# A change to a kernel

A Trainium2 kernel in raw Bass. Each change is traced through the code before it is run; then its result is given, and at the end why.

## The inputs

From the reference program:

~~~python
D_MODEL = 1024
BATCH = 1
SEQ = 256
DEPTH = 1
DEC_BATCH = 8
DEC_SEQ = 1
PAST_LEN = 2048
PAGE_SIZE = 128
HEAD_DIM = 64
N_HEADS = D_MODEL // HEAD_DIM
H_SB = N_HEADS // 2
H_DIL = N_HEADS - H_SB
D_SB = H_SB * HEAD_DIM
D_DIL = H_DIL * HEAD_DIM
ROT_DIM = HEAD_DIM // 4
ROPE_THETA = 500000.0
DILATED_PATTERNS = ((128, 1), (512, 4), (2048, 16))
WIN_MAX = max(w for w, _ in DILATED_PATTERNS)
Q_BLOCK = 128
SB_BIAS_INIT = -6.0
PEER_HEADS = 8
PEER_N_KEYS = 128
PEER_N_EXPERTS = PEER_N_KEYS * PEER_N_KEYS
PEER_D_KEY = 256
PEER_TOPK = 16
TOK_BLOCK = 128
NORM_EPS = 1e-6
kernel_name = "hymba_stickbreak_dilated_peer_step"
_drawn_inputs = setup_inputs
def setup_inputs(seed: int = 0) -> dict:
    key = jax.random.key(seed)
    ks = jax.random.split(key, 24)
    n_pages = PAST_LEN // PAGE_SIZE
    n_used = DEC_BATCH * n_pages
    n_phys = n_used + max(1, n_used // 4)
    buf = min(WIN_MAX, PAST_LEN)
    d_in = 3 * D_SB + 3 * D_DIL
    def nrm(k, shape, scale=1.0):
        return scale * jax.random.normal(k, shape, jnp.float32)
    page_table = jax.random.permutation(ks[0], n_phys)[:n_used].reshape(DEC_BATCH, n_pages).astype(jnp.int32)
    return {
        "x_prompt": nrm(ks[1], (BATCH, SEQ, D_MODEL)),
        "x_sample": nrm(ks[2], (DEC_BATCH, DEC_SEQ, D_MODEL)),
        "cache_sb_k": nrm(ks[3], (DEPTH, n_phys, PAGE_SIZE, H_SB, HEAD_DIM)),
        "cache_sb_v": nrm(ks[4], (DEPTH, n_phys, PAGE_SIZE, H_SB, HEAD_DIM)),
        "cache_dil_k": nrm(ks[5], (DEPTH, DEC_BATCH, buf, H_DIL, HEAD_DIM)),
        "cache_dil_v": nrm(ks[6], (DEPTH, DEC_BATCH, buf, H_DIL, HEAD_DIM)),
        "page_table": page_table,
        "c_prompt": nrm(ks[7], (BATCH, D_MODEL)),
        "c_sample": nrm(ks[8], (DEC_BATCH, D_MODEL)),
        "w_ada": nrm(ks[9], (DEPTH, D_MODEL, 6 * D_MODEL), 0.5 * D_MODEL ** -0.5),
        "b_ada": nrm(ks[10], (DEPTH, 6 * D_MODEL), 0.02),
        "norm_mix": 1.0 + nrm(ks[11], (DEPTH, D_MODEL), 0.02),
        "w_in": nrm(ks[12], (DEPTH, D_MODEL, d_in), D_MODEL ** -0.5),
        "sb_bias": SB_BIAS_INIT + nrm(ks[22], (DEPTH, H_SB), 0.1),
        "norm_out_sb": 1.0 + nrm(ks[13], (DEPTH, D_SB), 0.02),
        "norm_out_dil": 1.0 + nrm(ks[14], (DEPTH, D_DIL), 0.02),
        "w_out": nrm(ks[15], (DEPTH, D_MODEL, D_MODEL), D_MODEL ** -0.5),
        "norm_ffn": 1.0 + nrm(ks[16], (DEPTH, D_MODEL), 0.02),
        "w_peer_q": nrm(ks[17], (DEPTH, D_MODEL, PEER_HEADS * PEER_D_KEY), D_MODEL ** -0.5),
        "peer_sub_keys": nrm(ks[18], (DEPTH, PEER_HEADS, 2, PEER_N_KEYS, PEER_D_KEY // 2), (PEER_D_KEY // 2) ** -0.5),
        "peer_u": nrm(ks[19], (DEPTH, PEER_N_EXPERTS, D_MODEL), D_MODEL ** -0.5),
        "peer_v": nrm(ks[20], (DEPTH, PEER_N_EXPERTS, D_MODEL), PEER_HEADS ** -0.5),
        "norm_final": 1.0 + nrm(ks[21], (D_MODEL,), 0.02),
    }
def setup_inputs(seed=0):
    import zlib
    import numpy as np
    out = dict(_drawn_inputs(seed))
    spreads = {}
    factors = {'norm_mix': 2.949,
     'norm_out_sb': 8.0,
     'norm_out_dil': 8.0,
     'norm_ffn': 7.263,
     'norm_final': 2.753}
    for name, (base, spread) in spreads.items():
        noise = np.random.default_rng([zlib.crc32(name.encode()), seed]).standard_normal(out[name].shape)
        drawn = base * np.exp(spread * noise) if base else spread * noise
        out[name] = __import__('jax').numpy.asarray(drawn.astype(out[name].dtype))
    for name, factor in factors.items():
        out[name] = (out[name] * factor).astype(out[name].dtype)
    return out
~~~

## The kernel

This version passes the check below. Parts that the changes do not touch are left out, as marked.

~~~python
from contextlib import ExitStack
import numpy as np
import concourse.bass as bass
from concourse import mybir
F32 = mybir.dt.float32
I32 = mybir.dt.int32
U32 = mybir.dt.uint32
ALU = mybir.AluOpType
ACT = mybir.ActivationFunctionType
AX = mybir.AxisListType.X
P = 128
D = 1024
KC = D // P
SEQ = 256
NB = 8
NTOK = SEQ + NB
HD = 64
NH = 8
DG = NH * HD
NPG = 16
# ... lines 21 to 23 left out
ADA_CH, QKV_CH, OUT_CH, PQ_CH = 6 * D // WC, 6 * DG // WC, D // WC, 2 * D // WC
QA, KA, VA, QB_, KB_, VB_ = (DG * n for n in range(6))
CHUNKS = ADA_CH + QKV_CH + OUT_CH + PQ_CH
KVP = 2
KVS = 4
CPB = NPG // KVP
TOPK = 16
NKEY = 128
NSLOT = 8
# ... lines 33 to 38 stand in the diff
SCALE = HD ** -0.5
LOWEST = -3.0e38
MASKED = -1.0e30
# ... lines 42 to 48 stand in the diff
def constants():
    c = np.zeros((P, NCONST), np.float32)
    def put(name, a):
        at, n = _CONST[name]
        c[:a.shape[0], at:at + n] = a.reshape(a.shape[0], n)
    p, f = np.arange(P)[:, None], np.arange(P)[None, :]
    put("ident", (p == f).astype(np.float32))
    put("tri", (p >= f).astype(np.float32))
    put("ones", np.ones((P, P), np.float32))
    put("later", (p < f).astype(np.float32))
    def count(d):
        d = np.asarray(d)
        return sum(((d >= 0) & (d <= w) & (d % s == 0)).astype(np.float32) for w, s in ((128, 1), (512, 4), (2048, 16)))
    cnt = np.concatenate([count(p - f), count(P + p - f), count(p - f)], 1)
    put("cnt", cnt)
    put("dbias", np.where(cnt > 0, 0.0, MASKED).astype(np.float32))
    far = np.full(P, -1)
    mid, long = far.copy(), far.copy()
    mid[:DIL_ROWS] = 512 - 4 * np.arange(DIL_ROWS)
    mid[DIL_ROWS] = 0
    long[:DIL_ROWS] = 2048 - 16 * np.arange(DIL_ROWS)
    scnt = np.tile(count(np.concatenate([P - np.arange(P), mid, long])), (NB * NH, 1))
    put("scnt", scnt)
    put("sbias", np.where(scnt > 0, 0.0, MASKED).astype(np.float32))
    inv = np.float32(500000.0) ** (-np.arange(8, dtype=np.float32) / np.float32(8))
    pos = np.concatenate([np.arange(SEQ), np.full(P, PAST)]).astype(np.float32)
    ang = (pos[:, None] * inv[None, :]).astype(np.float32)
    rope = np.concatenate([np.cos(ang), np.sin(ang)], 1).reshape(3, P, 16).transpose(1, 0, 2)
# ... lines 77 to 84 stand in the diff
    def __init__(self, sem, base=0):
        self.sem, self.base, self.n = sem, base, 0
    def inc(self, instruction):
        instruction.then_inc(self.sem, 1)
# ... lines 89 to 93 left out
def build(nc, A):
    ctx = ExitStack()
    with ctx:
        def sb(name, shape, dt=F32):
            return ctx.enter_context(nc.sbuf_tensor(name, shape, dt))
        def sem(name):
            return ctx.enter_context(nc.semaphore(name))
        const = sb("const", [P, NCONST])
        def cst(name):
            at, n = _CONST[name]
            return const[:, at:at + n]
        ident, tri, ones, later = cst("ident"), cst("tri"), cst("ones"), cst("later")
        m_rows = sb("m_rows", [9, 4, D])
        m_all = sb("m_all", [P, 4, D])
        x = sb("x", [P, 3, D])
        H = sb("H", [P, 3, D])
        HT = sb("HT", [P, KC * NTOK])
        QKV = sb("QKV", [P, 3, 6 * DG])
        R = sb("R", [P, NSLOT, 2 * D])
        Z = sb("Z", [P, 3, NPG * NB * NH])
        nffn = sb("nffn", [9, D])
        b24 = sb("b24", [ADA_CH, WC])
        zd = sb("zd", [P, 3, NB * NH])
        zrow = sb("zrow", [NB * NH, 384])
        pd = sb("pd", [P, 3, NB * NH])
        cT = sb("cT", [P, KC, 9])
        bsel = sb("bsel", [ADA_CH, 2, 9])
        sbb = sb("sbb", [P, NH])
        gcol = sb("gcol", [P, KC])
        pages = sb("pages", [1, NB * NPG], I32)
        stat = sb("stat", [P, 32])
        ast = sb("ast", [P, 2, NPG, NH])
        selst = sb("selst", [NH, 2, NB])
        msk = sb("msk", [NH, DG])
        gall = sb("gall", [P, UNITS, TOPK])
        idx = sb("idx", [P, UNITS, TOPK], I32)
        idst = sb("idst", [P, 2, TOPK], I32)
        gst = sb("gst", [P, TOPK])
        dots = sb("dots", [P, TOPK])
        gel = sb("gel", [P, TOPK])
        wgt = sb("wgt", [P, TOPK])
        diag = sb("diag", [P, 4, P])
        hT = HT[:, :].rearrange("p (c n) -> p c n", c=KC)
        Rf = R[:, :, :].rearrange("p s n -> p (s n)")
        W = [R[:, s, :].rearrange("p (c n) -> p c n", c=KC) for s in range(WSLOTS)]
# ... lines 139 to 141 left out
        DK = [m_flat[:, s * 3 * DG:(s + 1) * 3 * DG].rearrange("p (g n) -> p g n", g=3) for s in range(2)]
        DV = [R[:, 6 + s, 0:3 * DG].rearrange("p (g n) -> p g n", g=3) for s in range(2)]
        subk = R[:, WSLOTS, :].rearrange("p (g n) -> p g n", g=16)
        QB = Rf[:, 6 * 2048:8 * 2048].rearrange("p (b n) -> p b n", b=NB)
        z4 = Z[:, 0, :].rearrange("p (g b h) -> p g b h", g=NPG, b=NB)
        z1, zt, zl = Z[:, 0, :], Z[:, 1, :], Z[:, 2, :]
        cwork = [Z[0:9, n, :] for n in range(3)]
        Hf = H[:, :, :].rearrange("p t n -> p (t n)")
        aw = [Hf[:, n * 768:(n + 1) * 768].rearrange("p (j n) -> p j n", j=2) for n in range(3)]
        stq = Hf[:, 2304:2560].rearrange("p (t n) -> p t n", t=2)
        stk = Hf[:, 2560:2816].rearrange("p (t n) -> p t n", t=2)
        qk = HT[:, 0:512]
        pT = HT[:, 512:1280].rearrange("p (j n) -> p j n", j=2)
        Qf = QKV[:, :, :].rearrange("p t n -> p (t n)")
# ... lines 156 to 162 stand in the diff
        tsm = tw[:, 1536:2048]
        tv = [tsm[:, 0:16], tsm[:, 16:32]]
        tif = [tsm[:, 32:48], tsm[:, 48:64]]
        cv, ctop_d, ctop_e = tsm[:, 64:80], tsm[:, 80:96], tsm[:, 96:112]
        eidf, row_f, col_f, e1f, e2f = (tsm[:, 112 + 16 * n:128 + 16 * n] for n in range(5))
        tst = tsm[:, 200:204]
        tiu = [sb("tiu0", [P, TOPK], U32), sb("tiu1", [P, TOPK], U32)]
        ciu = sb("ciu", [P, TOPK], U32)
        cint = sb("cint", [P, 2, TOPK], U32)
        ps = ctx.enter_context(nc.psum_tensor("ps", [P, 8, 512], F32))
        names = """c9_in c_in x_in small_in w_used sel_ready ada_mm ada_ev bc_mm bc_ev cs_ready cT_mm cT_ev m1_ready
          h_ssq h_rt h_ready hT_mm hT_ev qkv_ev qb_mm qb_ev k_used rot_done new_out kv_out z_l z_abs z_suf
          z_s z_e zz_a dk_used qd_mm qd_ev dT_mm dm_ready de_ready dp_ready dU_mm pd_ev rots st_ready t_mm t_ev
          sc_mm s_l s_t s_L s_mm s_a s_e s_am o_mm o_ev d_zm d_e d_p d_tr d_pT d_o d_oe ast_ready v_used
          msk_ready oA_mm vd_used pdst_ready mskd_ready oB_mm mg_ready mg_mm mg_ev out_ev m2_ready bc2_mm
          bc2_ev pq_mm pq_ev score_mm score_ev top_done id_st g_st dot_done gel_done w_done diag_done
          e_used ff_ready f_rt y_ready y_out hr_mm hr_ev dve act
          kst dst sbs dis tks subk_in z_v topsm tope fin_in""".split()
        s = {n: sem(n) for n in names}
        w_ready = [sem(f"w_ready{n}") for n in range(WSLOTS)]
        k_ready = [sem(f"k_ready{n}") for n in range(KVS)]
        v_ready = [sem(f"v_ready{n}") for n in range(KVS)]
        dk_ready = [sem(f"dk_ready{n}") for n in range(2)]
        dv_ready = [sem(f"dv_ready{n}") for n in range(2)]
# ... lines 187 to 189 left out
        DILS = ((0, P, bass.ds(PAST - P, P)), (1, DIL_ROWS, bass.ds(PAST - 512, DIL_ROWS, step=4)),
                (2, DIL_ROWS, bass.ds(0, DIL_ROWS, step=16)))
# ... lines 192 to 199 left out
        def window_rows(eng, to, b, slot, src, new, ready):
            rows = src[bass.ds(b, 1), :].rearrange("a (r n) -> (a r) n", n=DG)
            for g, n, sel in DILS:
                eng.dma_start(to[slot][0:n, g, :], rows[sel, :]).then_inc(ready[slot], 16)
            eng.dma_start(to[slot][DIL_ROWS:DIL_ROWS + 1, 1, :],
                          new[bass.ds(b, 1), (PAST - 1) * DG:]).then_inc(ready[slot], 16)
        @block.sync
        def _(sp):
            sp.dma_start(cwork[0], A["c9"]).then_inc(s["c9_in"], 16)
            sp.dma_start(const[:, :], A["consts"]).then_inc(s["c_in"], 16)
            sp.dma_start(cwork[2], A["norm_mix"].to_broadcast([9, D])).then_inc(s["c_in"], 16)
            sp.dma_start(b24[:, :], A["b_ada"]).then_inc(s["c_in"], 16)
            for t in range(3):
                sp.dma_start(x[0:TP[t], t, :], A["x"][t * P:t * P + TP[t], :]).then_inc(s["x_in"], 16)
            sp.dma_start(nffn[:, :], A["norm_ffn"].to_broadcast([9, D])).then_inc(s["small_in"], 16)
            sp.dma_start(sbb[:, :], A["sb_bias"].to_broadcast([P, NH])).then_inc(s["small_in"], 16)
            sp.dma_start(gcol[:, :], A["g_out"]).then_inc(s["small_in"], 16)
            sp.dma_start(pages[:, :], A["pages"]).then_inc(s["small_in"], 16)
            sp.wait_ge(s["small_in"], 64)
            def page_chunk(b, c, cache, ready, waits):
                for sm, v in waits:
                    sp.wait_ge(sm, v)
                for g in range(KVP):
                    page = sp.value_load(pages[0:1, bass.ds(b * NPG + c * KVP + g, 1)], min_val=0, max_val=cache.shape[0] - 1)
                    sp.dma_start(KV[c % KVS][:, g, :],
                                 cache[bass.ds(page, 1)].rearrange("a p n -> (a p) n")).then_inc(ready[c % KVS], 16)
# ... lines 226 to 248 left out
            for name, col in (("sb_k", KA), ("sb_v", VA), ("dil_k", KB_), ("dil_v", VB_)):
                for t in range(2):
                    sp.dma_start(A[name + "_p"][t * P:(t + 1) * P, :], QKV[:, t, col:col + DG]).then_inc(s["kv_out"], 16)
            for name, col in (("sb_k_n", KA), ("sb_v_n", VA)):
                sp.dma_start(A[name], QKV[0:NB, 2, col:col + DG]).then_inc(s["kv_out"], 16)
# ... lines 254 to 277 left out
            sp.dma_start(subk, A["subk"].rearrange("p (g n) -> p g n", g=16)).then_inc(s["subk_in"], 16)
# ... lines 279 to 281 left out
            sp.dma_start(m_all[:, SHIFT2, :], A["norm_final"].to_broadcast([P, D])).then_inc(s["fin_in"], 16)
            for n, (t, dst) in enumerate(((0, A["y_p"][0:P, :]), (1, A["y_p"][P:SEQ, :]), (2, A["y_s"]))):
                sp.wait_ge(s["y_ready"], n + 1)
                sp.dma_start(dst, H[0:TP[t], t, :]).then_inc(s["y_out"], 16)
# ... lines 286 to 288 left out
            sp.wait_ge(s["y_out"], 48)
        @block.gpsimd
        def _(pool):
            for k in range(WSLOTS):
                pool.dma_start(R[:, k, :], A["wts"][k]).then_inc(w_ready[k], 16)
# ... lines 294 to 302 left out
            for t in range(3):
# ... lines 304 to 311 left out
                for out, a, b in ((rot[0], x1, cos), (rot[1], x2, sin), (rot[2], x2, cos), (rot[3], x1, sin)):
                    last = pool.tensor_tensor(out, a, b, ALU.mult)
# ... lines 314 to 316 left out
                pool.tensor_tensor(x2, rot[2], rot[3], ALU.add).then_inc(s["rot_done"], 1)
            pool.wait_ge(s["rot_done"], 6)
            pool.dma_start(A["dil_k_s"][:, (PAST - 1) * DG:], QKV[0:NB, 2, KB_:KB_ + DG]).then_inc(s["new_out"], 16)
            pool.dma_start(A["dil_v_s"][:, (PAST - 1) * DG:], QKV[0:NB, 2, VB_:VB_ + DG]).then_inc(s["new_out"], 16)
# ... lines 321 to 323 left out
            for b in range(2):
                window_rows(pool, DK, b, b, A["dil_k"], A["dil_k_s"], dk_ready)
            weight_rounds(9, 10)
            with pool.Fori(1, NB // 2) as i:
                for j in range(2):
                    pool.wait_ge(s["dk_used"], i * 2 + (j - 1))
                    window_rows(pool, DK, i * 2 + j, j, A["dil_k"], A["dil_k_s"], dk_ready)
            weight_rounds(10, CHUNKS // WSLOTS)
            def head_rows(i, par, first):
                pool.wait_ge(s["top_done"], i + 1)
                pool.tensor_copy(idst[:, par, :], idx[:, bass.ds(i, 1), :].rearrange("p a n -> p (a n)")
                                 ).then_inc(s["id_st"], 1)
                wait_apart(pool, s["id_st"], i + 1)
                for k in range(TOPK):
                    if first and row_slot(k) < WSLOTS:
                        pool.wait_ge(s["w_used"], CHUNKS - WSLOTS + row_slot(k) + 1)
                    elif first and row_slot(k) == WSLOTS:
                        pool.wait_ge(s["score_mm"], UNITS)
                    if not (first and k < NSLOT):
                        wait_apart(pool, s["e_used"], i * TOPK + (k - NSLOT + 1))
                    pool.indirect_dma_start(
                        out=R[:, row_slot(k), :], out_offset=None, in_=A["uv"],
                        in_offset=bass.IndirectOffsetOnAxis(ap=idst[:, par, k:k + 1], axis=0),
                    ).then_inc(e_ready[k % NSLOT], 16)
            head_rows(0, 0, True)
            head_rows(1, 1, False)
            with pool.Fori(1, NH) as i:
# ... lines 351 to 363 stand in the diff
            def w_round(r, k):
                pe.wait_ge(w_ready[k], r * 16 + 16)
            pe.wait_ge(s["c_in"], 48)
            pe.wait_ge(s["cs_ready"], 1)
# ... lines 368 to 379 left out
            def spread_rows(order, n, banks, mm, ev):
                for m, slot in enumerate(q for q in order for _ in range(2)):
                    if m >= len(banks):
                        pe.wait_ge(ev, n + m - len(banks) + 1)
                    pe.matmul(ps[:, banks[m % len(banks)], :], ident[0:9, 8:9].to_broadcast([9, P]),
                              m_rows[:, slot, (m % 2) * 512:(m % 2 + 1) * 512], start=True, stop=True).then_inc(mm, 1)
            def turn_tile(n0, t, banks, ready, mm):
                pe.wait_ge(ready, n0 + t + 1)
                if t < 2:
                    for half, bank in enumerate(banks):
                        for c in range(4):
                            last = pe.transpose(ps[:, bank, c * P:(c + 1) * P],
                                                H[:, t, (4 * half + c) * P:(4 * half + c + 1) * P], ident)
                        last.then_inc(mm, 1)
                else:
                    for c in range(KC):
                        last = pe.transpose(ps[:, banks[0], c * NB:(c + 1) * NB], H[0:NB, t, c * P:(c + 1) * P],
# ... lines 397 to 599 left out
            def query_group(r, k, j, first):
# ... lines 601 to 605 left out
                for c in range(KC):
                    last = pe.matmul(ps[:, j, 0:NTOK], W[k][:, c, j * P:(j + 1) * P], hT[:, c, :],
                                     start=(c == 0), stop=(c == KC - 1))
                last.then_inc(s["w_used"] if j else s["pq_mm"], 1)
            def score_group(r, k, j, first):
# ... lines 611 to 614 left out
                for t in range(2):
                    last = pe.matmul(ps[:, 2 + j, t * P:(t + 1) * P], eq[:, j, t * P:(t + 1) * P],
                                     subk[:, bass.ds(m, 1), :].rearrange("p a n -> p (a n)"), start=True, stop=True)
# ... lines 618 to 624 left out
            pq_round(0, True)
            with pe.Fori(1, 2) as r:
                pq_round(r, False)
            pe.wait_ge(s["pq_ev"], 16)
# ... lines 629 to 639 stand in the diff
                for q in range(2):
                    pe.matmul(ps[:, banks + q, :], zeroP, H[:, t, q * 512:(q + 1) * 512], start=True, stop=False,
                              skip_group_check=True)
                with pe.Fori(0, NH) as h:
                    for k in range(TOPK):
                        pe.wait_ge(s["diag_done"], h * TOPK + (t * 128 + k + 1))
                        for q in range(2):
                            last = pe.matmul(ps[:, banks + q, :], diag[:, k % 4, :],
                                             R[:, row_slot(k), D + q * 512:D + (q + 1) * 512],
                                             start=False, stop=False, skip_group_check=True)
                        last.then_inc(s["e_used"], 1)
            zeroP = tw[:, 2048:2048 + P]
            pe.wait_ge(s["z_v"], 1)
            experts(0, 4)
# ... lines 654 to 665 stand in the diff
            act.wait_ge(s["c9_in"], 16)
            act.activation(cwork[1], cwork[0], ACT.Exp, scale=-1.0).then_inc(s["act"], 1)
            act.wait_ge(s["cT_mm"], 1)
            act.activation(cT[:, :, :], ps[:, 7, 0:72].rearrange("p (c n) -> p c n", c=KC), ACT.Copy
                           ).then_inc(s["cT_ev"], 1)
            def stage_sel(a, k):
                act.activation(bsel[:, k % 2, :], ident[0:ADA_CH, bass.ds(a, 1)].to_broadcast([ADA_CH, 9]), ACT.Copy
                               ).then_inc(s["sel_ready"], 1)
            def ada_ev(r, sel, k, slot, bank):
                a = (r + sel) * WSLOTS + k
                act.wait_ge(s["ada_mm"], a + 1)
                act.activation(m_rows[:, bass.ds(slot, 1), k * WC:(k + 1) * WC].rearrange("p a n -> p (a n)"),
                               ps[0:9, bank + k % 2, 0:WC], ACT.Copy).then_inc(s["ada_ev"], 1)
# ... lines 679 to 686 left out
            def spread_ev(order, n, banks, mm, ev):
                for m, slot in enumerate(q for q in order for _ in range(2)):
                    act.wait_ge(mm, n + m + 1)
                    act.activation(m_all[:, slot, (m % 2) * 512:(m % 2 + 1) * 512], ps[:, banks[m % len(banks)], :],
                                   ACT.Copy).then_inc(ev, 1)
            spread_ev((SHIFT1, SCALE1), 0, (4, 5, 6, 7), s["bc_mm"], s["bc_ev"])
            def turn_ev(n0, mm, ev):
                for n in range(5):
                    act.wait_ge(mm, n0 + n + 1)
                    if n < 4:
                        t, half = divmod(n, 2)
                        act.activation(hT[:, 4 * half:4 * half + 4, t * P:(t + 1) * P],
                                       ps[:, n, :].rearrange("p (c n) -> p c n", c=4), ACT.Copy).then_inc(ev, 1)
                    else:
                        act.activation(hT[:, :, SEQ:NTOK], ps[:, 4, 0:64].rearrange("p (c n) -> p c n", c=KC), ACT.Copy
# ... lines 702 to 712 left out
            def queries_ev(mm, ev):
                for b in range(NB):
                    act.wait_ge(mm, b + 1)
                    act.activation(QB[:, b, :], ps[:, 4 + b % 4, :], ACT.Copy).then_inc(ev, 1)
# ... lines 717 to 720 left out
            def stage_pair(g, colq, colk):
                act.activation(stq, QKV[:, 0:2, bass.ds(colq + g * P, P)], ACT.Copy)
                act.activation(stk, QKV[:, 0:2, bass.ds(colk + g * P, P)], ACT.Copy).then_inc(s["st_ready"], 1)
            def turned_pair(i):
                act.wait_ge(s["t_mm"], i + 1)
                act.activation(qk, ps[:, 0, :], ACT.Copy).then_inc(s["t_ev"], 1)
# ... lines 727 to 750 left out
            def stage_b(i, j, first, src, ready, used):
# ... lines 752 to 754 left out
                act.activation(selst[:, j, :], cst("unit8")[0:NH, bass.ds(i * NB, NB)], ACT.Copy).then_inc(ready, 1)
# ... lines 756 to 763 left out
            def dilated_turned(g):
                act.wait_ge(s["d_tr"], g + 1)
                act.activation(pT, ps[:, 1:3, 0:384], ACT.Copy).then_inc(s["d_pT"], 1)
# ... lines 767 to 794 left out
            act.activation(zrow[:, :], zrow[:, :], ACT.Exp, bias=stat[0:64, 9:10], scale=SCALE).then_inc(s["de_ready"], 1)
            stage_b(NB - 1, 1, False, zsrc, s["ast_ready"], s["oA_mm"])
            act.wait_ge(s["dU_mm"], 1)
            act.activation(pd[:, :, :], ps[:, 2, 0:192].rearrange("p (g n) -> p g n", g=3), ACT.Copy).then_inc(s["pd_ev"], 1)
            act.wait_ge(s["ff_ready"], 1)
            act.activation(stat[:, 4:8], stat[:, 10:14], ACT.Sqrt).then_inc(s["f_rt"], 1)
# ... lines 801 to 808 left out
            act.wait_ge(s["ff_ready"], 2)
            act.activation(stat[0:NB, 8:10], stat[0:NB, 14:16], ACT.Sqrt).then_inc(s["f_rt"], 1)
            spread_ev((SHIFT2, SCALE2, GATE2), 2, (4, 5, 6, 7), s["bc2_mm"], s["bc2_ev"])
# ... lines 812 to 814 left out
            def pq_ev(r, k, first):
                for j in range(2):
                    m = r * 8 + (2 * k + j)
                    if j == 0:
                        act.wait_ge(s["pq_mm"], r * 4 + (k + 1))
                    else:
# ... lines 821 to 828 stand in the diff
                    h = r * 4 + k
                    act.wait_ge(s["score_mm"], m + 1)
                    act.activation(S[:, bass.ds(h, 2, step=NH), j, :],
                                   ps[:, 2 + j, 0:256].rearrange("p (t n) -> p t n", t=2), ACT.Copy
# ... lines 833 to 839 left out
                if k == 2:
                    top_exp(0)
            for k in range(WSLOTS):
                pq_ev(1, k, False)
# ... lines 844 to 860 stand in the diff
                    for q in range(2):
                        last = act.activation(wgt[:, k + q:k + q + 1], gel[:, k + q:k + q + 1], ACT.Copy,
                                              scale=gst[:, k + q:k + q + 1])
                    last.then_inc(s["w_done"], 1)
                    act.wait_ge(s["w_done"], i * (TOPK // 2) + (k // 2 + 1))
# ... lines 866 to 877 stand in the diff
                    if top is not None and k == 13:
                        top_exp(top)
            def final_root(t):
                act.wait_ge(s["ff_ready"], t + 3)
                act.activation(stat[0:TP[t], 17:18], stat[0:TP[t], 16:17], ACT.Sqrt).then_inc(s["f_rt"], 1)
# ... lines 883 to 889 left out
            head_weights(2 * NH, decode=True)
# ... lines 891 to 893 left out
        def _(dve):
            ch = Count(s["dve"])
            def step(ins):
                ch.inc(ins)
                ch.wait(dve)
            dve.wait_ge(s["act"], 1)
            dve.wait_ge(s["c9_in"], 16)
            step(dve.tensor_scalar(cwork[1], cwork[1], 1.0, None, ALU.add))
            step(dve.reciprocal(cwork[1], cwork[1]))
            dve.tensor_tensor(cwork[0], cwork[0], cwork[1], ALU.mult).then_inc(s["cs_ready"], 1)
            def sums(n):
                for t in range(3):
                    last = dve.tensor_tensor_reduce(H[0:TP[t], t, :], x[0:TP[t], t, :], x[0:TP[t], t, :], 1.0, 0.0,
                                                    ALU.mult, ALU.add, stat[0:TP[t], t:t + 1])
                step(last)
                dve.tensor_scalar(stat[:, 0:3], stat[:, 0:3], 1.0 / D, EPS, ALU.mult, ALU.add).then_inc(s["h_ssq"], 1)
                dve.wait_ge(s["h_rt"], n)
                step(dve.reciprocal(stat[:, 0:3], stat[:, 4:7]))
            def modulate(scale, shift):
                for t in range(3):
# ... lines 914 to 916 left out
                    dve.tensor_tensor(H[0:n, t, :], H[0:n, t, :], b, ALU.add).then_inc(s["h_ready"], 1)
# ... lines 918 to 928 left out
            def page_scores(b, chunks):
                kc = Count(s["kst"], b * CPB + chunks[0])
                for c in chunks:
# ... lines 932 to 936 left out
                    dve.tensor_reduce(z4[:, c * KVP:(c + 1) * KVP, bass.ds(b, 1), :].rearrange("p g a h -> p g (a h)"),
                                      kv.rearrange("p g (h d) -> p g h d", h=NH), AX, ALU.add).then_inc(s["k_used"], 1)
# ... lines 939 to 944 left out
            with dve.Fori(0, NH // 2) as g:
                dve.wait_ge(s["sc_mm"], g + 1)
                for j in range(2):
                    dve.tensor_scalar(aw[0][:, j, :], ps[:, 1 + j, 0:384], SCALE, sbb[:, bass.ds(g * 2 + j, 1)],
                                      ALU.mult, ALU.add).then_inc(s["s_l"], 1)
# ... lines 950 to 955 left out
                dve.tensor_tensor(both(aw[1]), both(aw[1]), lat, ALU.mult).then_inc(s["s_L"], 1)
# ... lines 957 to 963 left out
                dve.tensor_tensor(both(aw[2]), both(aw[2]), lat, ALU.mult).then_inc(s["s_am"], 1)
# ... lines 965 to 968 left out
            def dilated_max(g):
# ... lines 970 to 980 left out
                dve.tensor_scalar(stat[:, 20:24], stat[:, 24:28], -SCALE, None, ALU.mult).then_inc(s["d_zm"], 1)
# ... lines 982 to 999 left out
            def window_scores(g, j):
# ... lines 1001 to 1005 left out
                dve.tensor_reduce(zd[:, :, bass.ds(g * (2 * NH) + j * NH, NH)],
                                  kv.rearrange("p g (h d) -> p g h d", h=NH), AX, ALU.add).then_inc(s["dk_used"], 1)
            dve.wait_ge(s["k_used"], NB * CPB)
            zv = z1.rearrange("p (n h) -> p n h", h=NH)
            dve.scalar_tensor_tensor(zv, zv, SCALE, sbb[:, :].rearrange("p (a h) -> p a h", a=1).to_broadcast([P, P, NH]),
                                     ALU.mult, ALU.add).then_inc(s["z_l"], 1)
# ... lines 1012 to 1016 left out
            for g in range(NPG - 2, -1, -1):
                nxt = slice((g + 1) * 64, (g + 2) * 64)
                ins = dve.tensor_tensor(zt[:, g * 64:(g + 1) * 64], zl[:, nxt], zt[:, nxt], ALU.add)
# ... lines 1020 to 1030 left out
            def block_rows(i, j, first, mm, per, ready, used):
# ... lines 1032 to 1034 left out
                dve.tensor_tensor(msk[:, :], ps[0:NH, 6 + j, :], cst("hmask")[0:NH, :], ALU.mult).then_inc(ready, 1)
# ... lines 1036 to 1052 left out
            step(dve.tensor_tensor(zrow[:, :], ps[0:64, 1, 0:384], cst("sbias")[0:64, :], ALU.add))
            step(dve.tensor_reduce(stat[0:64, 8:9], zrow[:, :], AX, ALU.max))
            dve.tensor_scalar(stat[0:64, 9:10], stat[0:64, 8:9], -SCALE, None, ALU.mult).then_inc(s["dm_ready"], 1)
            dve.wait_ge(s["de_ready"], 1)
            step(dve.tensor_tensor_reduce(zrow[:, :], zrow[:, :], cst("scnt")[0:64, :], 1.0, 0.0, ALU.mult, ALU.add,
                                          stat[0:64, 8:9]))
            step(dve.reciprocal(stat[0:64, 8:9], stat[0:64, 8:9]))
            dve.tensor_scalar(zrow[:, :], zrow[:, :], stat[0:64, 8:9], None, ALU.mult).then_inc(s["dp_ready"], 1)
# ... lines 1061 to 1078 left out
            dve.tensor_scalar(stat[:, 10:14], stat[:, 10:14], 1.0 / DG, EPS, ALU.mult, ALU.add).then_inc(s["ff_ready"], 1)
            page_rows(NB - 1, 1)
            dve.wait_ge(s["f_rt"], 1)
            step(dve.reciprocal(stat[:, 10:14], stat[:, 4:8]))
# ... lines 1083 to 1085 left out
            dve.tensor_copy(QKV[0:NB, 2, QA:QA + DG], ps[0:NB, 3, :])
# ... lines 1087 to 1092 left out
            def merge_ev(n):
                dve.wait_ge(s["mg_mm"], n + 1)
                if n < 4:
                    t, half = divmod(n, 2)
                    dve.tensor_tensor(hT[:, 4 * half:4 * half + 4, t * P:(t + 1) * P],
                                      ps[:, (0, 5, 1, 2)[n], :].rearrange("p (c n) -> p c n", c=4),
                                      gcol[:, 4 * half:4 * half + 4].rearrange("p (c a) -> p c a", a=1).to_broadcast([P, 4, P]),
                                      ALU.mult).then_inc(s["mg_ev"], 1)
                else:
                    dve.tensor_tensor(hT[:, :, SEQ:NTOK], ps[:, 6, 0:64].rearrange("p (c n) -> p c n", c=KC),
                                      gcol[:, :].rearrange("p (c a) -> p c a", a=1).to_broadcast([P, KC, NB]),
                                      ALU.mult).then_inc(s["mg_ev"], 1)
# ... lines 1105 to 1107 left out
            step(dve.tensor_copy(QKV[0:NB, 2, QB_:QB_ + DG], ps[0:NB, 4, :]))
            step(group_sums(2))
            dve.tensor_scalar(stat[0:NB, 14:16], stat[0:NB, 14:16], 1.0 / DG, EPS, ALU.mult, ALU.add).then_inc(s["ff_ready"], 1)
            dve.wait_ge(s["f_rt"], 2)
            step(dve.reciprocal(stat[0:NB, 14:16], stat[0:NB, 8:10]))
            group_scale(2)
            merge_ev(4)
# ... lines 1115 to 1121 stand in the diff
                c = slice(k * WC, (k + 1) * WC)
                dve.wait_ge(s["w_used"], ADA_CH + QKV_CH + k + 1)
                if k:
                    dve.wait_ge(s["out_ev"], k)
                g1 = m_all[:, GATE1:GATE1 + 1, c].to_broadcast([P, 2, WC])
                tmp = tw[:, 0:512].rearrange("p (t n) -> p t n", t=2)
                dve.tensor_tensor(tmp, ps[:, 2 * (k % 2), :].rearrange("p (t n) -> p t n", t=2), g1, ALU.mult)
                step(dve.tensor_tensor(tw[0:NB, 512:768], ps[0:NB, 2 * (k % 2) + 1, 0:WC], m_rows[0:NB, GATE1, c], ALU.mult))
                dve.tensor_tensor(x[:, 0:2, c], x[:, 0:2, c], tmp, ALU.add)
                dve.tensor_tensor(x[0:NB, 2, c], x[0:NB, 2, c], tw[0:NB, 512:768], ALU.add).then_inc(s["out_ev"], 1)
# ... lines 1132 to 1145 left out
            def grid(a):
                return a.rearrange("p (k j) -> p k j", k=TOPK)
            def along(a, dim):
                if dim == 1:
                    return a.rearrange("p (k j) -> p k j", j=1).to_broadcast([P, TOPK, TOPK])
                return a.rearrange("p (k j) -> p k j", k=1).to_broadcast([P, TOPK, TOPK])
            TOPSTEPS = 22
            def choose(i, scores=UNITS):
                dve.wait_ge(s["score_ev"], scores)
                tk = Count(s["tks"], i * TOPSTEPS)
                tk.inc(dve.tensor_copy(sc, S[:, bass.ds(i, 1), :, :].rearrange("p a c n -> p (a c n)")))
# ... lines 1157 to 1163 left out
                tk.inc(dve.tensor_tensor(grid(cand), along(tv[0], 1), along(tv[1], 2), ALU.add))
# ... lines 1165 to 1175 left out
                for want, o in ((row_f, oh), (col_f, oh2)):
                    last = dve.tensor_tensor(grid(o), along(want, 1), along(cst("iota"), 2), ALU.is_equal)
                tk.inc(last)
                tk.wait(dve)
                for c, o in ((0, oh), (1, oh2)):
                    last = dve.tensor_tensor(grid(o), grid(o), along(tif[c], 2), ALU.mult)
                tk.inc(last)
                tk.wait(dve)
                dve.tensor_reduce(e1f, grid(oh), AX, ALU.add)
                tk.inc(dve.tensor_reduce(e2f, grid(oh2), AX, ALU.add))
                tk.wait(dve)
                tk.inc(dve.scalar_tensor_tensor(eidf, e1f, float(NKEY), e2f, ALU.mult, ALU.add))
                tk.wait(dve)
                dve.tensor_copy(idx[:, bass.ds(i, 1), :].rearrange("p a n -> p (a n)"), eidf)
                dve.wait_ge(s["tope"], i + 1)
                tk.inc(dve.tensor_reduce(tst[:, 0:1], ctop_e, AX, ALU.add))
                tk.wait(dve)
                tk.inc(dve.reciprocal(tst[:, 1:2], tst[:, 0:1]))
                tk.wait(dve)
# ... lines 1195 to 1206 stand in the diff
            def finish(t, bank, acc, value, gate):
                n = TP[t]
                dve.wait_ge(acc, value)
                dve.wait_ge(s["fin_in"], 16)
                a = ps[0:n, bank:bank + 2, :]
                Ht = H[0:n, t, :].rearrange("p (a n) -> p a n", a=2)
                step(dve.tensor_tensor(Ht, a, gate.rearrange("p (a n) -> p a n", a=2), ALU.mult))
                step(dve.tensor_tensor(x[0:n, t, :], x[0:n, t, :], H[0:n, t, :], ALU.add))
                step(dve.tensor_tensor_reduce(H[0:n, t, :], x[0:n, t, :], x[0:n, t, :], 1.0, 0.0, ALU.mult, ALU.add,
                                              stat[0:n, 18:19]))
                dve.tensor_scalar(stat[0:n, 16:17], stat[0:n, 18:19], 1.0 / D, EPS, ALU.mult, ALU.add
                                  ).then_inc(s["ff_ready"], 1)
                dve.wait_ge(s["f_rt"], t + 3)
                step(dve.reciprocal(stat[0:n, 19:20], stat[0:n, 17:18]))
                dve.scalar_tensor_tensor(H[0:n, t, :], x[0:n, t, :], stat[0:n, 19:20], m_all[0:n, SHIFT2, :], ALU.mult, ALU.mult
                                         ).then_inc(s["y_ready"], 1)
            for i in range(2):
                for _ in choose(i, scores=2 * i + 2):
                    pass
            with dve.Fori(0, NH) as h:
                dot_rows(h, 0, beside=choose(h + 2))
            finish(0, 4, s["e_used"], NH * TOPK, m_all[:, GATE2, :])
            with dve.Fori(0, NH - 1) as h:
# ... lines 1230 to 1238 stand in the diff
         ("sb_k_n", (NB, DG), (1, NB, 1, NH, HD)), ("sb_v_n", (NB, DG), (1, NB, 1, NH, HD)),
         ("dil_k_s", (NB, PAST * DG), (1, NB, PAST, NH, HD)), ("dil_v_s", (NB, PAST * DG), (1, NB, PAST, NH, HD))]
def kernel(**inputs):
    import concourse.bacc as _bacc
    from concourse.bass_utils import run_bass_kernel_spmd as _run
    a = {k: np.asarray(v) for k, v in inputs.items()}
    def chunks(w):
        return w.reshape(KC, P, -1, WC).transpose(2, 1, 0, 3).reshape(-1, P, KC * WC)
    arrays = {
        "consts": constants(),
        "c9": np.concatenate([a["c_sample"], a["c_prompt"]], 0),
        "x": np.concatenate([a["x_prompt"].reshape(SEQ, D), a["x_sample"].reshape(NB, D)], 0),
        "b_ada": a["b_ada"].reshape(ADA_CH, WC),
        "norm_mix": a["norm_mix"].reshape(1, D),
        "norm_ffn": a["norm_ffn"].reshape(1, D),
        "norm_final": a["norm_final"].reshape(1, D),
        "sb_bias": a["sb_bias"].reshape(1, NH),
        "g_out": np.concatenate([a["norm_out_sb"], a["norm_out_dil"]], -1).reshape(KC, P).T,
        "pages": a["page_table"].reshape(1, NB * NPG),
        "wts": np.concatenate([chunks(w) for w in (a["w_ada"][0][:, :2 * D], a["w_in"][0], a["w_ada"][0][:, 2 * D:],
                                                   a["w_out"][0], a["w_peer_q"][0])], 0),
        "subk": a["peer_sub_keys"].reshape(16, NKEY, P).transpose(2, 0, 1).reshape(P, 16 * NKEY),
        "sb_k": a["cache_sb_k"].reshape(-1, P, DG),
        "sb_v": a["cache_sb_v"].reshape(-1, P, DG),
        "dil_k": a["cache_dil_k"].reshape(NB, PAST * DG),
        "dil_v": a["cache_dil_v"].reshape(NB, PAST * DG),
        "uv": np.concatenate([a["peer_u"][0], a["peer_v"][0]], -1),
    }
    arrays = {k: np.ascontiguousarray(v) for k, v in arrays.items()}
    nc = _bacc.Bacc("TRN2", target_bir_lowering=False, num_devices=1)
    A = {k: nc.dram_tensor("in_" + k, v.shape, mybir.dt.from_np(v.dtype), kind="ExternalInput").ap()
         for k, v in arrays.items()}
    for name, shape, _ in _OUTS:
        A[name] = nc.dram_tensor("out_" + name, shape, F32, kind="ExternalOutput").ap()
    build(nc, A)
    r = _run(nc, [{"in_" + k: v for k, v in arrays.items()}], core_ids=[0])
    return tuple(r.results[0]["out_" + name].reshape(final) for name, _, final in _OUTS)
~~~

## The check

Each version is built for the chip and then run in the instruction-level simulator with its race detector on. The run must end, and the outputs must be finite and agree with the reference within bounds. A version can fail by a data race, a semaphore race, a deadlock, NaN or inf, wrong values, a read of memory that it has not written, or a refusal by the build. The simulator fills memory that was never written with NaN and refuses most reads of bytes that still belong to an earlier tile.

## Change 1, to the kernel above

~~~diff
--- before.py
+++ after.py
@@ -33,6 +33,7 @@
 DIL_ROWS = 96
 UNITS = 2 * NH + 1
 PAIRS = NB * NH
+HALF = 8
 SHIFT1, SCALE1 = 2, 3
 GATE1, SHIFT2, SCALE2, GATE2 = range(4)
 EPS = 1e-6
@@ -42,7 +43,7 @@
 _CONST = {}
 _at = 0
 for _name, _n in (("ident", P), ("tri", P), ("ones", P), ("later", P), ("cnt", 384), ("dbias", 384),
-                  ("scnt", 384), ("sbias", 384), ("rope", 48), ("hmask", DG), ("unit8", 64), ("rep8", 64), ("fold8", NB), ("iota", TOPK)):
+                  ("scnt", 384), ("sbias", 384), ("rope", 48), ("hmask", DG), ("unit8", 64), ("rep8", P), ("fold8", NB), ("iota", TOPK)):
     _CONST[_name] = (_at, _n)
     _at += _n
 NCONST = _at
@@ -77,8 +78,8 @@
     put("rope", np.ascontiguousarray(rope).astype(np.float32))
     put("hmask", (np.arange(NH)[:, None] == (np.arange(DG) // HD)[None, :]).astype(np.float32))
     put("unit8", np.tile(np.eye(8, dtype=np.float32).reshape(1, 64), (P, 1)))
-    put("rep8", np.tile(np.eye(NB, dtype=np.float32), (1, NH)))
-    put("fold8", np.tile(np.eye(NB, dtype=np.float32), (NH, 1)))
+    put("rep8", np.tile(np.eye(NB, dtype=np.float32), (1, 2 * NH)))
+    put("fold8", np.tile(np.eye(NB, dtype=np.float32), (2 * NH, 1)))
     put("iota", np.tile(np.arange(TOPK, dtype=np.float32), (P, 1)))
     return c
 class Count:
@@ -156,7 +157,8 @@
         S = Qf[:, 0:UNITS * 2 * NKEY].rearrange("p (i c n) -> p i c n", i=UNITS, c=2)
         tw = Qf[:, 6144:9216]
         eq = Z[:, 0, 0:2 * 512].rearrange("p (j n) -> p j n", j=2)
-        eqz = Z[:, 1, :]
+        eqz = Z[:, 1:3, :].rearrange("p a n -> p (a n)")
+        eqz4 = eqz.rearrange("p (m g n) -> p g m n", g=2, n=PAIRS)
         def row_slot(k):
             return (5, 6, 7, 0, 1, 2, 3, 4)[k % NSLOT]
         sc, rep, cand, crep, oh, oh2 = (tw[:, n * 256:(n + 1) * 256] for n in range(6))
@@ -351,13 +353,14 @@
                 head_rows(i * 2, 0, False)
                 head_rows(i * 2 + 1, 1, False)
             pool.wait_ge(s["top_done"], UNITS)
-            pool.tensor_copy(idst[:, 0, :], idx[:, UNITS - 1, :]).then_inc(s["id_st"], 1)
+            pool.tensor_copy(idst[0:PAIRS, 0, 0:HALF], idx[0:PAIRS, UNITS - 1, 0:HALF])
+            pool.tensor_copy(idst[PAIRS:P, 0, 0:HALF], idx[PAIRS:P, UNITS - 1, HALF:TOPK]).then_inc(s["id_st"], 1)
             pool.wait_ge(s["id_st"], UNITS)
-            for k in range(TOPK):
+            for k in range(HALF):
                 pool.wait_ge(s["e_used"], (UNITS - 1) * TOPK + (k - NSLOT + 1))
                 pool.indirect_dma_start(
-                    out=R[0:PAIRS, row_slot(k), :], out_offset=None, in_=A["uv"],
-                    in_offset=bass.IndirectOffsetOnAxis(ap=idst[0:PAIRS, 0, k:k + 1], axis=0),
+                    out=R[:, row_slot(k), :], out_offset=None, in_=A["uv"],
+                    in_offset=bass.IndirectOffsetOnAxis(ap=idst[:, 0, k:k + 1], axis=0),
                 ).then_inc(e_ready[k % NSLOT], 16)
         @block.tensor
         def _(pe):
@@ -629,11 +632,11 @@
             for j in range(2):
                 for h in range(NH):
                     m = 2 * h + j
-                    last = pe.matmul(ps[0:PAIRS, 0, j * NKEY:(j + 1) * NKEY], eqz[:, m * PAIRS:(m + 1) * PAIRS],
+                    last = pe.matmul(ps[:, 0, j * NKEY:(j + 1) * NKEY], eqz[:, m * P:(m + 1) * P],
                                      subk[:, m, :], start=(h == 0), stop=(h == NH - 1))
             last.then_inc(s["score_mm"], 1)
             for q in range(2):
-                last = pe.matmul(ps[0:PAIRS, 6 + q, :], cst("rep8")[0:NB, :], H[0:NB, 2, q * 512:(q + 1) * 512],
+                last = pe.matmul(ps[:, 6 + q, :], cst("rep8")[0:NB, :], H[0:NB, 2, q * 512:(q + 1) * 512],
                                  start=True, stop=True)
             last.then_inc(s["hr_mm"], 1)
             def experts(t, banks):
@@ -654,12 +657,12 @@
             pe.wait_ge(s["hr_ev"], 1)
             experts(1, 6)
             pe.wait_ge(s["score_ev"], UNITS)
-            for k in range(TOPK):
+            for k in range(HALF):
                 pe.wait_ge(s["diag_done"], (UNITS - 1) * TOPK + k + 1)
                 for q in range(2):
-                    last = pe.matmul(ps[0:NB, q, :], diag[0:PAIRS, k % 4, 0:NB],
-                                     R[0:PAIRS, row_slot(k), D + q * 512:D + (q + 1) * 512],
-                                     start=(k == 0), stop=(k == TOPK - 1))
+                    last = pe.matmul(ps[0:NB, q, :], diag[:, k % 4, 0:NB],
+                                     R[:, row_slot(k), D + q * 512:D + (q + 1) * 512],
+                                     start=(k == 0), stop=(k == HALF - 1))
                 last.then_inc(s["e_used"], 1)
         @block.scalar
         def _(act):
@@ -821,8 +824,9 @@
                         act.wait_ge(s["w_used"], r * 4 + (ADA_CH + QKV_CH + OUT_CH + k + 1))
                     if not (first and k == 0):
                         act.wait_ge(s["score_mm"], m - 1)
-                    act.activation(eqz[:, bass.ds(r * (4 * (2 * PAIRS + NB)) + (k * (2 * PAIRS + NB) + j * PAIRS), NB)],
-                                   ps[:, j, SEQ:NTOK], ACT.Copy)
+                    h = r * 4 + k
+                    act.activation(eqz4[:, :, m, h * NB:(h + 1) * NB],
+                                   ps[:, j, SEQ:NTOK].rearrange("p (a n) -> p a n", a=1).to_broadcast([P, 2, NB]), ACT.Copy)
                     act.activation(eq[:, j, 0:SEQ], ps[:, j, 0:SEQ], ACT.Copy).then_inc(s["pq_ev"], 1)
                 for j in range(2):
                     m = r * 8 + (2 * k + j)
@@ -844,17 +848,21 @@
                 if k == 1:
                     top_exp(1)
             act.wait_ge(s["score_mm"], 17)
-            act.activation(S[0:PAIRS, UNITS - 1, :, :], ps[0:PAIRS, 0, 0:2 * NKEY].rearrange("p (c n) -> p c n", c=2),
+            act.activation(S[:, UNITS - 1, :, :], ps[:, 0, 0:2 * NKEY].rearrange("p (c n) -> p c n", c=2),
                            ACT.Copy).then_inc(s["score_ev"], 1)
             act.wait_ge(s["hr_mm"], 1)
-            act.activation(H[0:PAIRS, 2, :].rearrange("p (a n) -> p a n", a=2), ps[0:PAIRS, 6:8, :], ACT.Copy
+            act.activation(H[:, 2, :].rearrange("p (a n) -> p a n", a=2), ps[:, 6:8, :], ACT.Copy
                            ).then_inc(s["hr_ev"], 1)
-            def weights(i):
+            def weights(i, decode):
                 act.wait_ge(s["top_done"], i + 1)
-                act.activation(gst[:, :], gall[:, bass.ds(i, 1), :].rearrange("p a n -> p (a n)"), ACT.Copy
-                               ).then_inc(s["g_st"], 1)
+                if decode:
+                    act.activation(gst[0:PAIRS, 0:HALF], gall[0:PAIRS, i, 0:HALF], ACT.Copy)
+                    act.activation(gst[PAIRS:P, 0:HALF], gall[PAIRS:P, i, HALF:TOPK], ACT.Copy).then_inc(s["g_st"], 1)
+                else:
+                    act.activation(gst[:, :], gall[:, bass.ds(i, 1), :].rearrange("p a n -> p (a n)"), ACT.Copy
+                                   ).then_inc(s["g_st"], 1)
                 act.wait_ge(s["g_st"], i + 1)
-                for k in range(0, TOPK, 2):
+                for k in range(0, HALF if decode else TOPK, 2):
                     act.wait_ge(s["dot_done"], i * TOPK + (k + 2))
                     act.activation(gel[:, k:k + 2], dots[:, k:k + 2], ACT.Gelu_apprx_tanh).then_inc(s["gel_done"], 1)
                     act.wait_ge(s["gel_done"], i * (TOPK // 2) + (k // 2 + 1))
@@ -866,12 +874,11 @@
                     for q in range(2):
                         yield k + q
             def head_weights(i, first=False, top=None, decode=False):
-                for k in weights(i):
+                for k in weights(i, decode):
                     if not (first and k < 4):
                         act.wait_ge(s["e_used"], i * TOPK + (k - 3))
                     if decode:
-                        act.activation(diag[0:PAIRS, k % 4, 0:NB], cst("fold8")[0:PAIRS, :], ACT.Copy,
-                                       scale=wgt[0:PAIRS, k:k + 1]).then_inc(s["diag_done"], 1)
+                        act.activation(diag[:, k % 4, 0:NB], cst("fold8"), ACT.Copy, scale=wgt[:, k:k + 1]).then_inc(s["diag_done"], 1)
                     else:
                         act.activation(diag[:, k % 4, :], ident, ACT.Copy, scale=wgt[:, k:k + 1]
                                        ).then_inc(s["diag_done"], 1)
@@ -1115,7 +1122,6 @@
             dve.wait_ge(s["kv_out"], 160)
             dve.wait_ge(s["new_out"], 32)
             dve.memset(eqz, 0.0)
-            step(dve.memset(S[:, UNITS - 1, :, :].rearrange("p b n -> p (b n)"), 0.0))
             dve.memset(tw[:, 2048:2048 + P], 0.0).then_inc(s["z_v"], 1)
             dve.wait_ge(s["bc2_ev"], 2)
             for k in range(OUT_CH):
@@ -1195,12 +1201,12 @@
                 dve.tensor_scalar(gall[:, bass.ds(i, 1), :].rearrange("p a n -> p (a n)"), ctop_e, tst[:, 1:2], None,
                                   ALU.mult).then_inc(s["top_done"], 1)
                 assert tk.n == TOPSTEPS, tk.n
-            def dot_rows(i, t, n=P, beside=()):
+            def dot_rows(i, t, rows=TOPK, beside=()):
                 parts = iter(beside)
-                for k in range(TOPK):
+                for k in range(rows):
                     dve.wait_ge(e_ready[k % NSLOT], i * 32 + 16 * (k // NSLOT + 1))
-                    u = R[0:n, row_slot(k), 0:D]
-                    dve.tensor_tensor_reduce(u, u, H[0:n, t, :], 1.0, 0.0, ALU.mult, ALU.add, dots[0:n, k:k + 1]
+                    u = R[:, row_slot(k), 0:D]
+                    dve.tensor_tensor_reduce(u, u, H[:, t, :], 1.0, 0.0, ALU.mult, ALU.add, dots[:, k:k + 1]
                                              ).then_inc(s["dot_done"], 1)
                     if k % 4 == 3:
                         next(parts, None)
@@ -1230,9 +1236,9 @@
                 dot_rows(h + 8, 1, beside=choose(h + 10))
             dot_rows(2 * NH - 1, 1)
             dve.wait_ge(s["hr_ev"], 1)
-            dot_rows(2 * NH, 2, n=PAIRS)
+            dot_rows(2 * NH, 2, rows=HALF)
             finish(1, 6, s["e_used"], 2 * NH * TOPK, m_all[:, GATE2, :])
-            finish(2, 0, s["e_used"], UNITS * TOPK, m_rows[0:NB, GATE2, :])
+            finish(2, 0, s["e_used"], 2 * NH * TOPK + HALF, m_rows[0:NB, GATE2, :])
 _OUTS = [("y_p", (SEQ, D), (1, SEQ, D)), ("y_s", (NB, D), (NB, 1, D)),
          ("sb_k_p", (SEQ, DG), (1, 1, SEQ, NH, HD)), ("sb_v_p", (SEQ, DG), (1, 1, SEQ, NH, HD)),
          ("dil_k_p", (SEQ, DG), (1, 1, SEQ, NH, HD)), ("dil_v_p", (SEQ, DG), (1, 1, SEQ, NH, HD)),
~~~

### Trace

1. Hunks in order.
 - `HALF = 8` is new.
 - `rep8` grows from 64 to 128 columns. `rep8` and `fold8` data tile `2 * NH` = 16 times.
 - `eqz` becomes Z planes 1 and 2, with the view `eqz4`.
 - Pool: the last unit's indices are copied in two halves to `idst`, then 8 gathers of 128 rows.
 - PE: bank 0 scores and banks 6/7 replication write 128 partitions; the decode loop runs 8 trips with K = 128.
 - ACT: `eqz4` staging; copies to `S` and `H[:, 2]` on all rows; split `gst`; `diag` on 128 rows.
 - DVE: the `S` memset goes, and `dot_rows` takes `rows`. `finish(2, ...)` waits for 264.

2. Constants. `_CONST["rep8"]` has n = 128; `np.tile(eye(8), (1, 16))` is (8, 128), so `put` reshapes to (8, 128). `fold8` is (128, 8) with n = 8. `NCONST` = 512 + 1536 + 48 + 512 + 64 + 128 + 8 + 16 = 2824. The DMA loads `const[:, :]` whole, and `constants()` starts from zeros. Names and sizes agree.

3. Space: `const` is now 11296 bytes per partition. Adding the printed allocations:
 - `m_rows`, `m_all` 32768; `x`, `H` 24576; `HT` 8448; `QKV` 36864; `R` 65536; `Z` 12288. Running total 191776.
 - `nffn` 4096, `b24` 1024, `zd`, `zrow`, `pd` 3072, `cT` 288, `bsel` 72, `sbb` and `gcol` 64, `pages` 512, `stat` 128. Running total 201032.
 - `ast` 1024, `selst` 64, `msk` 2048, `gall` and `idx` 2176, `idst` 128, four [P, 16] tiles 256, `diag` 2048, `tiu`, `ciu`, `cint` 320. Total 209096.
 
 The Trainium skill gives about 208 KiB usable, about 212,800 bytes, so about 3,700 remain. The growth is 256. The names on the left-out lines 139 to 141 (`KV`, `m_flat`) are not printed as allocations. It fits as far as the print shows.

4. `eqz` layout. Z is [P, 3, 1024], so `eqz` has 2048 columns, and `p (m g n) -> p g m n` with g = 2, n = 64 gives m = 16. The write for (m, h) covers columns m*128 + g*64 + h*8 + b, g = 0, 1.
 - First: r = 0, k = 0, j = 0: m = 0, h = 0, columns 0..7 and 64..71.
 - Middle: r = 1, k = 0, j = 1: m = 9, h = 4, columns 1184..1191 and 1248..1255.
 - Last: m = 15, h = 7, columns 1976..1983 and 2040..2047.
 
 PE reads `eqz[:, m * P:(m + 1) * P]` with m = 2h + j, so output partition g*64 + h*8 + b gets head h, token b, and zeros elsewhere. Eight accumulating matmuls per j therefore give both halves the same scores. `h` is assigned before use, and r is 0 or 1 in Python. The input is PSUM with a middle dim of size 1 broadcast to 2, the form already used on `sbb`; out and in are both [P, 2, 8].

5. Is the wider memset safe on `zl`, which is Z plane 2? The stick-breaking chain (`z_l`, `z_abs`, `z_suf`, `z_s`, `z_e`) precedes `stage_b`. If `zsrc` were `zl`, its last reader would be `stage_b(NB - 1, ...)`, which raises `ast_ready`. DVE runs `page_rows(NB - 1, 1)` before the memset and consumes products of that staging. The definition of `zsrc` and the waits of `block_rows` are left out; nothing printed contradicts the order.
 
 Do ACT's writes follow the memset? DVE raises `out_ev` after it, and normalisation, transposes and `pq_mm` come after that. PE reads `eqz` after `pe.wait_ge(s["pq_ev"], 16)`.

6. Removed memset with its `step`. It cleared `S[:, UNITS - 1]` because ACT's score copy did not write rows 64..127. Now ACT writes `S[:, UNITS - 1, :, :]` on 128 rows from `ps[:, 0, 0:256]`, both column halves of which PE wrote on 128 rows. The `kv_out` and `new_out` waits stay. `Count` counts in Python, so one increment fewer moves the later waits with it. The tw memset still raises `z_v` after the eqz memset, and the vector queue is FIFO.

7. PSUM. In bank 0 the j = 1 group's start clears `has_written` bits for the bank, but the j = 0 group is complete and its data stays. Banks 6/7 take M = 128 from `rep8`; earlier ACT reads there (`spread_ev`) precede the `pq_ev` increments PE has waited on. ACT then fills `H[:, 2, :]` after `hr_mm`, so PE's read of `H[0:NB, 2]` is over. Rows 64..127 of that plane held `aw`, `stq`, `stk`, used only in the attention phase. `experts(1, 6)` waits for `hr_ev`.

8. Pool copies. Rows 0..63 take columns 0..7 and rows 64..127 columns 8..15, starts equal on both sides, I32 to I32. Only the second copy increments. Could the first be unfinished at `id_st` = 17? The Trainium skill warns that Q7 cores are not barriered between consecutive instructions, but it also has an instruction complete only when all eight cores signal, idle ones included. A core takes instructions in its own order, so cores 0..3 reach the second only after their share of the first. This suspicion closes.
 
 Overwriting `idst[:, 0]` follows unit 15's waits up to `e_used` 248, past all of unit 14's 240.

9. Gathers. k = 0 waits for 249, unit 15's k = 8 in slot 5; k = 7 waits for 256, its k = 15 in slot 4. Each `e_ready` stands at 16 * 32 = 512 and rises to 528; `dot_rows(16, 2, rows=HALF)` waits for 512 + 16 on each. All 128 rows of R and H plane 2 are written before the dots.

10. ACT decode. The two `gst` copies cover rows 0..63 and 64..127, columns 0..7; the second raises `g_st` to 17 and the wait asks 17, with ACT FIFO. Pairs k = 0, 2, 4, 6 wait for `dot_done` 258..264, and DVE supplies 8 over 256. `gel_done` and `w_done` go 129..132. `diag` waits for `e_used` 253 at k = 0 (unit 15, k = 12, slot 0), and 260 at k = 7 (own k = 3, slot 3). PE's `diag_done` waits are 257..264.

11. PE decode. Row p contributes `wgt[p, k]` to column p % 8, summing both halves and all heads: 8 steps times two halves are the 16 experts. Start at k = 0, stop at k = 7, on banks 0 and 1 after `score_ev` = 17. `e_used` ends at 264, exactly `2 * NH * TOPK + HALF`. No printed wait asks for 272; lines 286 to 288 and 891 to 893 are left out.

12. Callers: `dot_rows(h, 0, beside=...)`, `(h + 8, 1, beside=...)`, `(2 * NH - 1, 1)` and the new one fit the signature; `weights` has one printed caller. Top-16 runs on 128 partitions, and the duplicate rows see equal inputs, so both halves pick the same ordered list.

13. Weighing: no fault was found. The riskiest new access is Z plane 2 being zeroed and reused; the printed order, `page_rows(NB - 1, 1)` before `dve.memset(eqz, 0.0)` and the `out_ev` chain before `pq_mm`, closes it as far as visible. Space is tight but fits. The forecast is a pass.

Verdict before the run: it passes the check (chance of passing: 88 in 100).

### Result

The version failed with a data race.

~~~text
RaceCondition: Serialization hazard (Pool instruction with Q7 core 4 reading SBUF partitions 64-79 then Pool instruction with Q7 core 0 reading SBUF partitions 64-79): the earlier instruction completes at semaphore $227 >= 512 and engine Pool has only waited for $227 >= 496 when the current instruction issues; two Q7 cores both reading, or both writing, the same 16 SBUF partitions at the same time can corrupt data and hang the Pool engine (seen on trn2 hardware). Make the Pool engine wait for the earlier instruction's completion before it issues the current one.
Earlier instruction:
I-2669 :  PL DMACopy out=[dt.float32@R_set+10240:[[16384, 128], [1, 2048]]] in=[dt.float32@in_uv_set:[[2048, 16384], [1, 2048]], dt.int32@idst_set+24:[[32, 128], [1, 1]], R[Pool_last_index_2667]] queue=qPoolDynamic mode=Copy oob_is_err=True cce_op=AluOpType.bypass single_packet=False ant_dge_precooked=False  update:S[e_ready0]+=16
Current instruction:
I-2730 :  PL TensorCopy out=[dt.int32@idst_set+2048:[[32, 64], [1, 8]]] in=[dt.int32@idx_set+17672:[[272, 64], [1, 8]]]  update:S[id_st]++1
~~~

## Trying a fix

The earlier instruction reads `idst_set+24`: plane 1, column 8, so it is unit 15's gather k = 8, whose completion brings `e_ready[0]` to 16 * 32 = 512. The current one is the change's second index copy, +2048 = row 64 * 32. Q7 cores are counted from an operand's start partition: the 128-row gather reads partitions 64-79 with core 4, the copy with core 0. The gather's own `e_used` wait for 241 covers k = 0 only, hence 496. Unit 15's gathers k = 8 to 15 may all be open, one per slot. Pool has to wait for 512 on all eight `e_ready` before that copy. Waiting for `e_used` 256 would do too, but holds Pool for PE's use of the rows. The row-0 copy keeps its cores; no other printed Pool compute starts off partition 0.

~~~diff
--- before.py
+++ after.py
@@ -355,4 +355,6 @@
             pool.wait_ge(s["top_done"], UNITS)
             pool.tensor_copy(idst[0:PAIRS, 0, 0:HALF], idx[0:PAIRS, UNITS - 1, 0:HALF])
+            for k in range(NSLOT):
+                pool.wait_ge(e_ready[k], 2 * NH * 32)
             pool.tensor_copy(idst[PAIRS:P, 0, 0:HALF], idx[PAIRS:P, UNITS - 1, HALF:TOPK]).then_inc(s["id_st"], 1)
             pool.wait_ge(s["id_st"], UNITS)
~~~

Each slot has had 32 gathers before this point, so every wait asks for exactly 512, and all those gathers are already issued: no deadlock. The rise to 528 is issued after the waits. The existing `id_st` wait for 17 separates the shifted copy from the next gather's core 4. The remaining risks are the first copy, which has no increment of its own, and the change's later PSUM accesses, which this failure may have hidden. Chance of passing: 85 in 100.

The patched version passed the check.

The run confirms that waiting for 512 on all eight `e_ready` before the shifted copy removes the hazard and hides no further failure; the patched version was not run on a chip. It cures the fault. Each slot's last gather reads those partitions. The first decode gather can no longer go out while later ones of unit 15 are in flight. "no other printed Pool compute starts off partition 0" rests partly on left-out lines, which define the operands `x1`, `x2` and `rot`.

## Why change 1 failed

The rule that decides the case is the message's: where two different Q7 cores would both read, or both write, the same 16 partitions, Pool must know the earlier instruction complete before it issues the later one. A chip is exposed too, since the message reports corruption and hangs on trn2 hardware. The earlier whole-tile copy into `idst[:, 0, :]` was protected by starting at partition 0, where each core meets only its own partitions.

The trace in hindsight. Step 8 went wrong. On the Q7 cores it asked only whether the first copy could be unfinished at `id_st` = 17, so it compared the two copies with each other and closed the place; its other check covered only unit 14's gathers, whose `idst` half is overwritten. It noted "starts equal on both sides" without working out what start 64 does to the core numbering, and it never compared the second copy with gathers still in flight. Step 13 then found no fault and named the zeroing and reuse of Z plane 2 as the riskiest access, which it was not.

The printed code showed the start at 64 and the gathers in flight; that core 0 serves partitions 64-79 in the shifted copy is what the message reports. The copies sit behind `pool.wait_ge(s["top_done"], UNITS)`, which says nothing of unit 15's gathers, and the waits before it reach only `e_used` 248, the number step 8 itself wrote down for another purpose. Step 9 found that 249 stands for unit 15's k = 8, but used it only for slot reuse in `R`; that wait comes after the copies. In `head_rows` the copies cover all partitions, so they are no precedent for a copy starting at 64.

The byte total of 209096 and the counts 528, 264 and 132 recount correctly. The patched version keeps the counts and the total.

To carry over. When an operand of a Pool compute instruction starts at a nonzero partition, count the cores from that start. Where a different core reads, or writes, the same 16 partitions in another Pool instruction, gathers in flight included, check that the earlier of the two is known complete before the later one issues.
